# Building the expert-gate one-hots: work split between the vector, scalar and pool engines, and where the vector engine reads the choices

A Trainium2 kernel in raw Bass, reviewed for correctness before it was run.

## The reference

~~~python
import jax, jax.numpy as jnp
from jax import lax
import numpy as np
D_MODEL = 1024
BATCH = 1
SEQ = 128
DEPTH = 2
DEC_BATCH = 1
DEC_SEQ = 512
PAST_LEN = 128
GRID_W = 64
CHUNK = 128
D_MIX = D_MODEL
D_GMLP = D_MIX // 2
D_MLSTM = D_MIX - D_GMLP
H_GMLP = 4
H_MLSTM = 4
DH = D_MLSTM // H_MLSTM
CONV_K = 3
N_KEYS = 128
N_EXPERTS = N_KEYS * N_KEYS
PEER_HEADS = 8
PEER_TOPK = 16
D_KEY = 256
D_HALF = D_KEY // 2
N_GATES = 4 * H_MLSTM
D_IN = 2 * D_GMLP + 4 * D_MLSTM + N_GATES
SPLITS = [D_GMLP, 2 * D_GMLP, 2 * D_GMLP + 2 * D_MLSTM, 2 * D_GMLP + 3 * D_MLSTM, 2 * D_GMLP + 4 * D_MLSTM]
EPS = 1e-6
kernel_name = 'hybrid_gmlp_mlstm_peer_diffusion_step'
def rmsnorm(x, w=None):
    xf = x.astype(jnp.float32)
    y = xf * lax.rsqrt(jnp.mean(xf * xf, axis=-1, keepdims=True) + EPS)
    if w is not None:
        y = y * w.astype(jnp.float32)
    return y.astype(x.dtype)
def modulation(cond, w_mod, b_mod):
    m = jax.nn.silu(cond) @ w_mod + b_mod
    return jnp.split(m[:, None, :], 6, axis=-1)
def conv_ctx(x, w):
    S = x.shape[1]
    xp = jnp.pad(x, ((0, 0), (1, 1), (0, 0)))
    return sum(xp[:, j:j + S] * w[1, j] for j in range(CONV_K))
def conv_grid(x, w):
    B, S, C = x.shape
    rows = S // GRID_W
    xp = jnp.pad(x.reshape(B, rows, GRID_W, C), ((0, 0), (1, 1), (1, 1), (0, 0)))
    y = sum(xp[:, i:i + rows, j:j + GRID_W] * w[i, j] for i in range(CONV_K) for j in range(CONV_K))
    return y.reshape(B, S, C)
def chunk_gmlp(u, v, w_s, b_s):
    B, S, _ = u.shape
    nc = S // CHUNK
    vh = rmsnorm(v.reshape(B, S, H_GMLP, D_GMLP // H_GMLP)).reshape(B, nc, CHUNK, H_GMLP, D_GMLP // H_GMLP)
    mixed = jnp.einsum('hts,bcshd->bcthd', w_s, vh) + b_s.T[:, :, None]
    return u * mixed.reshape(B, S, D_GMLP)
def mlstm_scan(q, k, v, ig, lf, C0, n0, m0):
    B, H, S, _ = q.shape
    nc = S // CHUNK
    def to_chunks(a):
        return jnp.moveaxis(a.reshape(B, H, nc, CHUNK, *a.shape[3:]), 2, 0)
    xs = (to_chunks(q), to_chunks(k), to_chunks(v), to_chunks(ig), to_chunks(lf))
    causal = jnp.tril(jnp.ones((CHUNK, CHUNK), dtype=bool))
    def step(carry, inp):
        C, n, m = carry
        qc, kc, vc, ic, fc = inp
        b = jnp.cumsum(fc, axis=-1)
        dmat = jnp.where(causal, b[..., :, None] - b[..., None, :] + ic[..., None, :], -jnp.inf)
        prior = b + m[..., None]
        m_t = jnp.maximum(prior, jnp.max(dmat, axis=-1))
        w_intra = jnp.exp(dmat - m_t[..., None])
        w_prior = jnp.exp(prior - m_t)
        s = jnp.einsum('bhtd,bhsd->bhts', qc, kc) * w_intra
        num = w_prior[..., None] * jnp.einsum('bhtd,bhde->bhte', qc, C) + jnp.einsum('bhts,bhse->bhte', s, vc)
        den = w_prior * jnp.einsum('bhtd,bhd->bht', qc, n) + jnp.sum(s, axis=-1)
        h = num / jnp.maximum(jnp.abs(den), jnp.exp(-m_t))[..., None]
        bL = b[..., -1]
        log_end = bL[..., None] - b + ic
        m_new = jnp.maximum(bL + m, jnp.max(log_end, axis=-1))
        w_end = jnp.exp(log_end - m_new[..., None])
        decay = jnp.exp(bL + m - m_new)
        C_new = decay[..., None, None] * C + jnp.einsum('bhs,bhsd,bhse->bhde', w_end, kc, vc)
        n_new = decay[..., None] * n + jnp.einsum('bhs,bhsd->bhd', w_end, kc)
        return (C_new, n_new, m_new), h
    init = (C0.astype(jnp.float32), n0.astype(jnp.float32), m0.astype(jnp.float32))
    (C, n, m), hs = lax.scan(step, init, xs)
    return jnp.moveaxis(hs, 0, 2).reshape(B, H, S, DH), C, n, m
def token_mixers(h, conv_fn, C0, n0, m0, w_in, b_gate, conv_w, w_s, b_s, norm_w, w_out):
    B, S, _ = h.shape
    u, vs, qk, v, o, g = jnp.split(h @ w_in, SPLITS, axis=-1)
    y_a = chunk_gmlp(u, vs, w_s, b_s)
    q, k = jnp.split(jax.nn.silu(conv_fn(qk, conv_w)), 2, axis=-1)
    def heads(a):
        return a.reshape(B, S, H_MLSTM, DH).transpose(0, 2, 1, 3).astype(jnp.float32)
    q, k, v = heads(q), heads(k) * (DH ** -0.5), heads(v)
    gates = (g.reshape(B, S, 4, H_MLSTM).astype(jnp.float32) + b_gate.astype(jnp.float32)).transpose(2, 0, 3, 1)
    ig_f, lf_f = gates[0], jax.nn.log_sigmoid(gates[1])
    ig_b, lf_b = gates[2], jax.nn.log_sigmoid(gates[3])
    h_f, Cf, nf, mf = mlstm_scan(q, k, v, ig_f, lf_f, C0[:, 0], n0[:, 0], m0[:, 0])
    rev = lambda a: jnp.flip(a, axis=2)
    h_b, Cb, nb, mb = mlstm_scan(rev(q), rev(k), rev(v), rev(ig_b), rev(lf_b), C0[:, 1], n0[:, 1], m0[:, 1])
    hm = (h_f + rev(h_b)).transpose(0, 2, 1, 3)
    hm = rmsnorm(hm).reshape(B, S, D_MLSTM) * norm_w.astype(jnp.float32)
    y_b = hm.astype(h.dtype) * jax.nn.sigmoid(o)
    out = jnp.concatenate([y_a, y_b], axis=-1) @ w_out
    return out, (jnp.stack([Cf, Cb], axis=1), jnp.stack([nf, nb], axis=1), jnp.stack([mf, mb], axis=1))
def peer(h, w_pq, sub_keys, expert_u, expert_v):
    B, S, D = h.shape
    t = h.reshape(-1, D)
    T = t.shape[0]
    qh = (t @ w_pq).reshape(T, PEER_HEADS, 2, D_HALF).astype(jnp.float32)
    scores = jnp.einsum('thpd,hpkd->thpk', qh, sub_keys.astype(jnp.float32))
    s_top, i_top = lax.top_k(scores, PEER_TOPK)
    cand = s_top[:, :, 0, :, None] + s_top[:, :, 1, None, :]
    cand_idx = i_top[:, :, 0, :, None] * N_KEYS + i_top[:, :, 1, None, :]
    best, pos = lax.top_k(cand.reshape(T, PEER_HEADS, -1), PEER_TOPK)
    idx = jnp.take_along_axis(cand_idx.reshape(T, PEER_HEADS, -1), pos, axis=-1)
    gate = jax.nn.softmax(best, axis=-1).astype(h.dtype)
    def block(args):
        tb, ib, gb = args
        act = jax.nn.gelu(jnp.einsum('td,thkd->thk', tb, expert_u[ib]))
        return jnp.einsum('thk,thkd->td', gb * act, expert_v[ib])
    nb = T // CHUNK
    out = lax.map(block, (t.reshape(nb, CHUNK, D), idx.reshape(nb, CHUNK, PEER_HEADS, PEER_TOPK),
                          gate.reshape(nb, CHUNK, PEER_HEADS, PEER_TOPK)))
    return out.reshape(B, S, D)
def layer(x, mod, conv_fn, C0, n0, m0, w_in, b_gate, conv_w, w_s, b_s, norm_w, w_out,
          peer_wq, peer_keys, peer_u, peer_v):
    sh1, sc1, g1, sh2, sc2, g2 = mod
    hin = rmsnorm(x) * (1 + sc1) + sh1
    mix, state = token_mixers(hin, conv_fn, C0, n0, m0, w_in, b_gate, conv_w, w_s, b_s, norm_w, w_out)
    x = x + g1 * mix
    hin = rmsnorm(x) * (1 + sc2) + sh2
    x = x + g2 * peer(hin, peer_wq, peer_keys, peer_u, peer_v)
    return x, state
def setup_inputs(seed: int = 0) -> dict:
    key = jax.random.key(seed)
    ks = jax.random.split(key, 24)
    nrm = lambda k, shape, s: s * jax.random.normal(k, shape, jnp.float32)
    f_off = jnp.linspace(3.0, 6.0, H_MLSTM)
    z_off = jnp.zeros((H_MLSTM,), jnp.float32)
    gate_off = jnp.stack([z_off, f_off, z_off, f_off])
    return {
        'x_prompt': nrm(ks[0], (BATCH, SEQ, D_MODEL), 1.0),
        'x_sample': nrm(ks[1], (DEC_BATCH, DEC_SEQ, D_MODEL), 1.0),
        'state_C': nrm(ks[2], (DEC_BATCH, DEPTH, 2, H_MLSTM, DH, DH), DH ** -0.5),
        'state_n': nrm(ks[3], (DEC_BATCH, DEPTH, 2, H_MLSTM, DH), 1.0),
        'state_m': nrm(ks[4], (DEC_BATCH, DEPTH, 2, H_MLSTM), 0.5),
        'c': nrm(ks[5], (DEC_BATCH, D_MODEL), 1.0),
        'c_ctx': nrm(ks[6], (D_MODEL,), 1.0),
        'w_mod': nrm(ks[7], (DEPTH, D_MODEL, 6 * D_MODEL), 0.5 * D_MODEL ** -0.5),
        'b_mod': nrm(ks[8], (DEPTH, 6 * D_MODEL), 0.02),
        'w_in': nrm(ks[9], (DEPTH, D_MODEL, D_IN), D_MODEL ** -0.5),
        'b_gate': gate_off[None] + nrm(ks[10], (DEPTH, 4, H_MLSTM), 0.1),
        'conv_w': nrm(ks[11], (DEPTH, CONV_K, CONV_K, 2 * D_MLSTM), 0.3),
        'w_s': nrm(ks[12], (DEPTH, H_GMLP, CHUNK, CHUNK), CHUNK ** -0.5),
        'b_s': 1.0 + nrm(ks[13], (DEPTH, H_GMLP, CHUNK), 0.1),
        'mlstm_norm_w': 1.0 + nrm(ks[14], (DEPTH, D_MLSTM), 0.05),
        'w_out': nrm(ks[15], (DEPTH, D_MIX, D_MODEL), D_MIX ** -0.5),
        'peer_wq': nrm(ks[16], (DEPTH, D_MODEL, PEER_HEADS * D_KEY), D_MODEL ** -0.5),
        'peer_keys': nrm(ks[17], (DEPTH, PEER_HEADS, 2, N_KEYS, D_HALF), D_HALF ** -0.5),
        'peer_u': nrm(ks[18], (DEPTH, N_EXPERTS, D_MODEL), D_MODEL ** -0.5),
        'peer_v': nrm(ks[19], (DEPTH, N_EXPERTS, D_MODEL), 0.5),
        'final_norm_w': 1.0 + nrm(ks[20], (D_MODEL,), 0.05),
    }
def reference(x_prompt, x_sample, state_C, state_n, state_m, c, c_ctx, w_mod, b_mod, w_in, b_gate,
              conv_w, w_s, b_s, mlstm_norm_w, w_out, peer_wq, peer_keys, peer_u, peer_v, final_norm_w):
    B = x_prompt.shape[0]
    zC = jnp.zeros((B, 2, H_MLSTM, DH, DH), jnp.float32)
    zn = jnp.zeros((B, 2, H_MLSTM, DH), jnp.float32)
    zm = jnp.zeros((B, 2, H_MLSTM), jnp.float32)
    xp, xs = x_prompt, x_sample
    new_C, new_n, new_m = [], [], []
    for l in range(DEPTH):
        params = (w_in[l], b_gate[l], conv_w[l], w_s[l], b_s[l], mlstm_norm_w[l], w_out[l],
                  peer_wq[l], peer_keys[l], peer_u[l], peer_v[l])
        mod_ctx = modulation(c_ctx[None], w_mod[l], b_mod[l])
        mod_lat = modulation(c, w_mod[l], b_mod[l])
        xp, (Cl, nl, ml) = layer(xp, mod_ctx, conv_ctx, zC, zn, zm, *params)
        xs, _ = layer(xs, mod_lat, conv_grid, state_C[:, l], state_n[:, l], state_m[:, l], *params)
        new_C.append(Cl)
        new_n.append(nl)
        new_m.append(ml)
    y_prompt = rmsnorm(xp, final_norm_w)
    y_sample = rmsnorm(xs, final_norm_w)
    new_state_C = jnp.stack(new_C, axis=1).astype(x_prompt.dtype)
    new_state_n = jnp.stack(new_n, axis=1).astype(x_prompt.dtype)
    new_state_m = jnp.stack(new_m, axis=1).astype(x_prompt.dtype)
    return (y_prompt, y_sample, new_state_C, new_state_n, new_state_m)
_drawn_inputs = setup_inputs
def setup_inputs(seed=0):
    import zlib
    import numpy as np
    out = dict(_drawn_inputs(seed))
    spreads = {}
    factors = {'state_C': 4.438, 'state_n': 4.2, 'state_m': 6.365, 'mlstm_norm_w': 4.339}
    for name, (base, spread) in spreads.items():
        noise = np.random.default_rng([zlib.crc32(name.encode()), seed]).standard_normal(out[name].shape)
        drawn = base * np.exp(spread * noise) if base else spread * noise
        out[name] = __import__('jax').numpy.asarray(drawn.astype(out[name].dtype))
    for name, factor in factors.items():
        out[name] = (out[name] * factor).astype(out[name].dtype)
    return out
~~~

## The kernel before

This version passed the check below.

Parts that the change does not touch are left out, as marked.

~~~python
from contextlib import ExitStack
import concourse.bass as bass
from concourse import mybir
F32 = mybir.dt.float32
U32 = mybir.dt.uint32
ALU = mybir.AluOpType
ACT = mybir.ActivationFunctionType
AX = mybir.AxisListType
P = 128
D = 1024
KD = D // P
SAMPLE_TILES = 4
TILES = SAMPLE_TILES + 1
CTX = TILES - 1
T = TILES * P
NS = SAMPLE_TILES * P
DEPTH = 2
GRID_W = 64
HEADS = 4
DH = 128
R = 2 * HEADS
ROWS = 64
D_G = 512
D_IN = 2 * D_G + 4 * D_G + 4 * HEADS
N_KEYS = 128
N_EXPERTS = N_KEYS * N_KEYS
PH = 8
TOPK = 16
EPS = 1e-6
LOWEST = -3.0e38
DENSE = 3
ND = DENSE * P
GATHERED = (3, 4)
XB, XA = 32, 16
X0 = XB + XA
NX = ND - X0
PARTS, SHARES = P // XB, P // XA
MOVED = 2 * P - X0
USLOTS, VSLOTS = 8, 8
OCT = 8
BLOCKS = 6
KEPT = NX // BLOCKS
GW = NX - KEPT
BY_BLOCK = KEPT // OCT
FIRST_AT, NEXT_AT = 0, 24
SLOTS = 80
HIDDEN = TOPK - P // SHARES
BUNITS = P // PARTS // TOPK
ROUNDS = (0, 1, 1 + BUNITS, 1 + BUNITS + PH, 1 + BUNITS + 2 * PH)
UNITS = ROUNDS[-1]
STEADY, BY_STEP = 18, 4
HOTS = 3
BY_SCALAR = (4, 5, 4, 5)
BY_POOL = (2, 2, 2, 1)
HEAVY = (30, 32, 34, 36)
def up_to(n, share):
    return sum(share[m % 4] for m in range(n))
BY_VECTOR = [2 + OCT - BY_SCALAR[m] - BY_POOL[m] for m in range(4)]
def gathered_done(j):
    begun = HIDDEN + BY_STEP * max(0, min(j, STEADY) - 1)
    steps = range(STEADY, N_KEYS - 1)
    load = lambda s: 2 if s - NEXT_AT in HEAVY else 5
    return begun + (2 * UNITS * TOPK - HIDDEN - BY_STEP * (STEADY - 1)) * sum(load(s) for s in steps if s < j) // sum(load(s) for s in steps)
def rows_before(u, k):
    return u * TOPK + k - HIDDEN
def gathered_op(q):
    p, r = (q + TOPK) // (2 * TOPK), (q + TOPK) % (2 * TOPK)
    if p == 0:
        return "dot", 0, r - TOPK
    if p == UNITS:
        return "add", UNITS - 1, r
    if r == 0 or (r % 2 and r < 2 * TOPK - 1):
        return "dot", p, (r + 1) // 2
    return "add", p - 1, (r - 1) // 2
VA = DH + 1
class Lane:
    def __init__(self, eng, own):
        self.eng, self.own, self.sent, self.settled = eng, own, {}, {}
    def do(self, ins, sem=None):
# ... lines 80 to 88 left out
def build(nc, io):
    ctx = ExitStack()
    cleared, made = [], {}
    def sb(name, shape, dt=F32):
        return ctx.enter_context(nc.sbuf_tensor(name, shape, dt))
    def sem(name):
        if name not in made:
            made[name] = ctx.enter_context(nc.semaphore(name))
            cleared.append(made[name])
        return made[name]
    with ctx:
# ... lines 100 to 124 left out
        spare = sb("spare", [P, 2])
        iota_k = sb("iota_k", [P, N_KEYS])
        gate_rows = nc.dram_tensor("gate_rows", (2 * DEPTH, 2 * D), F32, kind="Internal").ap()
        gate_dram = nc.dram_tensor("expert_gates", (N_KEYS // 2, P, 2 * GW), F32, kind="Internal").ap()
        late_rows = nc.dram_tensor("late_rows", (2, P, D), F32, kind="Internal").ap()
        ctx_scores = nc.dram_tensor("context_scores", (P, 2 * D), F32, kind="Internal").ap()
        part_sums = nc.dram_tensor("part_sums", (2, P, D), F32, kind="Internal").ap()
        share_idx = nc.dram_tensor("share_experts", (XA, P), U32, kind="Internal").ap()
        share_gate = nc.dram_tensor("share_gates", (XA, P), F32, kind="Internal").ap()
        minus_m = nc.dram_tensor("minus_m_rows", (DEPTH * R, T), F32, kind="Internal").ap()
        part_rows = nc.dram_tensor("part_rows", (X0, D), F32, kind="Internal").ap()
# ... lines 136 to 138 left out
        ps = ctx.enter_context(nc.psum_tensor("ps", [P, 8, 512], F32))
# ... lines 140 to 179 left out
        gate_b = carve(kn_area, 0, 2, D)
        keys_t = carve(kn_area, 0, 2 * PH, N_KEYS)
        def rows(i):
            return gates_area[0:ROWS, i * T:(i + 1) * T]
# ... lines 184 to 189 left out
        NB_ = len(GATHERED)
# ... lines 191 to 200 left out
        eq_a = y_nat[:, 0:3, :]
        gate_s = [carve(big, 5120 + n * N_KEYS * KEPT, N_KEYS, KEPT) for n in range(2)]
        hot1 = carve(big, 21504, HOTS, OCT, P)
        hot2 = carve(big, 21504 + HOTS * OCT * P, HOTS, OCT, P)
        choice_t = carve(gates_area, 4 * T, 2, 3 * P)
        sc_b = carve(big, 27648, 2, 2 * PH, P)
        sc_4 = h_t[:, :, ND:T]
# ... lines 208 to 244 left out
        NB = DEPTH * 6
        NQ = D // 4
# ... lines 247 to 249 left out
        s_gu = [ctx.enter_context(nc.semaphore(f"u_row_{k}")) for k in range(USLOTS)]
        s_gv = [ctx.enter_context(nc.semaphore(f"v_row_{k}")) for k in range(VSLOTS)]
        TAIL = GATHERED + (2, 1, 0)
        for l in range(DEPTH):
            L = slice(l, l + 1)
# ... lines 255 to 336 left out
            JO = [0, 4, 1, 5, 2, 6, 3, 7]
            UO = (0, 3, 1, 2, CTX)
            NQK = 3 if first else 4
            U_DONE = (1, 2, 4, 6, 7)
            NPROJ = 4 * TILES
# ... lines 342 to 347 left out
            def mix_sync(sp):
# ... lines 349 to 366 left out
                sp.dma_start(bst[:, :], of("b_st", "a p h -> p (a h)")).then_inc(s_load, 16)
                sp.dma_start(normw, of("mlstm_norm_w", "a n -> a n").broadcast_to([P, D_G])).then_inc(s_load, 16)
                if first:
                    for j in range(3, 10):
# ... lines 371 to 385 left out
                sp.dma_start(gate1_b.rearrange("p c d -> p (c d)"),
                             gate_rows[2 * l:2 * l + 1].broadcast_to([P, 2 * D])).then_inc(s_grl, 16)
                sp.wait_ge(s_sc, HEADS)
                sp.wait_ge(s_kt, TILES)
# ... lines 390 to 415 left out
            def mix_tensor(pe):
# ... lines 417 to 476 left out
                pe.wait_ge(s_w[0], 16)
                for n, j in enumerate(JO):
                    if n == 1:
                        pe.wait_ge(s_gb, 3)
# ... lines 481 to 514 left out
                if first:
                    pe.wait_ge(s_gr, 2 * DEPTH)
                for q, row in enumerate((g_a, g_wp, g_em, g_we)):
                    for c in range(TILES):
                        n = (q * TILES + c) * ROWS
                        pe.transpose(ps[:, 4 + n // 512, n % 512:n % 512 + ROWS], row[:, c * P:(c + 1) * P], ident[0:ROWS, 0:ROWS])
                for r in range(R):
                    row = 32 * (r // HEADS) + r % HEADS
                    last = pe.matmul(ps[:, 7, r * TILES:(r + 1) * TILES], ident[0:ROWS, row:row + 1].broadcast_to([ROWS, P]),
                                     small[:, 2, :], start=True, stop=True)
                last.then_inc(s_ct, 1)
# ... lines 526 to 639 left out
            def mix_scalar(act):
# ... lines 641 to 704 left out
                act.dma_start(p_w.rearrange("p r t -> p (r t)"),
                              minus_m[R * l:R * (l + 1), :].rearrange("(o r) t -> o (r t)", o=1).broadcast_to([P, R * T])).then_inc(s_nm, 16)
                if first:
                    mod_rows(10)
# ... lines 709 to 793 left out
            def mix_pool(pool):
                if first:
# ... lines 796 to 802 left out
                    lane.do(pool.iota(iota16[:, :], pattern=[[1, TOPK]], base=0, channel_multiplier=0,
                                      allow_small_or_imprecise_dtypes=True))
                    lane.do(pool.iota(iota_k[:, :], pattern=[[1, N_KEYS]], base=0, channel_multiplier=0,
                                      allow_small_or_imprecise_dtypes=True))
                    lane.settle()
# ... lines 808 to 819 left out
                for n in range(R):
                    h, d = n // 2, n % 2
                    pool.wait_ge(s_e1, n + 1)
                    v = p_w[:, d * HEADS + h, :].rearrange("p (c t) -> p c t", t=P)
                    pool.tensor_tensor(v, v, cap[:, d:d + 1, :].broadcast_to([P, TILES, P]), ALU.add).then_inc(s_e2, 1)
                pool.wait_ge(s_pe, TILES)
                pool.wait_ge(s_cc, 1)
                pool.wait_ge(s_kn, 1)
                if first:
                    pool.wait_ge(s_grow, 16 * 2 * DEPTH)
                for n, c in enumerate(UO):
                    if n >= 2:
                        pool.wait_ge(s_u, n - 1)
                    pool.tensor_tensor(both(wv[n % 2]), v_a[:, c, :, :].unsqueeze(2).broadcast_to([P, HEADS, 2, VA]),
                                       cols[:, 3, c, :].rearrange("p (d h) -> p h d", d=2).unsqueeze(3).broadcast_to([P, HEADS, 2, VA]),
                                       ALU.mult).then_inc(s_wv, 1)
                pool.wait_ge(s_load, 16 * 5)
# ... lines 837 to 839 left out
            def mix_vector(dve):
                lane = Lane(dve, own)
                def mod_columns(j):
                    ll, m = j // 6, j % 6
                    dve.wait_ge(s_mcol, j + 1)
                    for n in range(2):
                        last = dve.scalar_tensor_tensor(
                            out=mod_t[:, ll, 8 * m:8 * m + 8, :].rearrange("p (q s) c -> p s q c", s=2)[:, n],
                            in0=ps[:, 7, n * P:(n + 1) * P].rearrange("p (q c) -> p q c", q=4)[:, :, 0:2],
                            scalar=1.0 if m in (1, 4) else 0.0,
                            in1=bmod_t[:, ll, 8 * m:8 * m + 8].rearrange("p (q s) -> p s q", s=2)[:, n].unsqueeze(2).broadcast_to([P, 4, 2]),
                            op0=ALU.add, op1=ALU.add)
                    last.then_inc(s_mod, 1)
# ... lines 853 to 954 left out
                by_c = lambda row: row.rearrange("p (c t) -> p c t", t=P)
                spread = lambda q: small[:, q, :].unsqueeze(2).broadcast_to([ROWS, TILES, P])
                lane.do(dve.tensor_scalar(g_nm, g_m, -1.0, None, ALU.mult))
                lane.do(dve.tensor_tensor(by_c(g_wp), by_c(g_m), spread(0), ALU.subtract))
# ... lines 959 to 978 left out
                for h in range(HEADS):
                    for d in range(2):
# ... lines 981 to 983 left out
                        v = p_w[:, r, :].rearrange("p (c t) -> p c t", t=P)
                        dve.tensor_tensor(v, v, cols[:, 0, :, r:r + 1].broadcast_to([P, TILES, P]), ALU.add).then_inc(s_e1, 1)
                    dve.wait_ge(s_sc, h + 1)
                    for d in range(2):
# ... lines 988 to 1000 left out
                lane.settle()
                lane.do(dve.tensor_tensor(v20, v20, rs2.unsqueeze(2).broadcast_to([P, 20, DH]), ALU.mult), s_vh)
                dve.wait_ge(s_pe, 3 * TILES)
                for h in range(HEADS):
# ... lines 1005 to 1038 left out
                def heads(t, x):
# ... lines 1040 to 1056 left out
                    lane.do(dve.tensor_tensor(h4[:, :, :, 0:DH], h4[:, :, :, 0:DH],
                                              den[:, 1, :].rearrange("p (h d) -> p h d", d=2).unsqueeze(3).broadcast_to([P, 2, 2, DH]), ALU.mult))
                    lane.settle()
                    lane.do(dve.tensor_tensor(hm[:, 2 * x * DH:(2 * x + 2) * DH].rearrange("p (h e) -> p h e", e=DH),
# ... lines 1061 to 1135 left out
            s_ce = sem("choices_copied")
            s_oh = sem("vector_one_hots")
            s_am = sem("scaled_one_hots")
            s_oh2 = sem("pool_one_hots")
            s_f = sem("gates_formed")
            s_fe = sem("gates_evacuated")
            s_gst = [sem(f"gates_stored_{n}") for n in range(2)]
# ... lines 1143 to 1157 left out
            NG = len(GATHERED)
            G0 = GATHERED[0]
            SKIPPED = X0 // OCT
            GROUPS = DENSE * (P // OCT) - SKIPPED
            UNIT = [(i, t, u - ROUNDS[i]) for i, t in enumerate((CTX, G0, CTX, G0)) for u in range(ROUNDS[i], ROUNDS[i + 1])]
# ... lines 1163 to 1166 left out
            def stream(sp, j, par):
                e = bass.ds(l * N_KEYS + j, 1)
                return (lambda: sp.dma_start(u_s[par], io["peer_ut"][e].rearrange("a p (k e) -> p (a k) e", e=P)).then_inc(s_us[par], 16),
                        lambda: sp.dma_start(v_s[par], io["peer_v"].rearrange("(e p) d -> e p d", p=P)[e].rearrange("a p d -> p (a d)")).then_inc(s_vs[par], 16))
            with nc.Block() as block:
                @block.sync
                def _(sp):
# ... lines 1174 to 1191 left out
                    for t in range(XA):
                        sp.dma_start(y_nat[SHARES * t:SHARES * (t + 1), CTX, :],
                                     part_rows[XB + t:XB + t + 1, :].broadcast_to([SHARES, D])).then_inc(s_qr, 16)
                    for part in range(PARTS):
                        sp.dma_start(y_nat[XB * part:XB * (part + 1), G0, :], part_rows[0:XB, :]).then_inc(s_qr, 16)
                    sp.wait_ge(s_s, 4 * PH)
                    sp.dma_start(gate_b.rearrange("p c d -> p (c d)"),
                                 gate_rows[2 * l + 1:2 * l + 2].broadcast_to([P, 2 * D])).then_inc(s_grl, 16)
                    sp.wait_ge(s_sbe, 2 * PH)
                    sp.dma_start(ctx_scores.rearrange("p (g k) -> p g k", k=P), sc_b[:, 1, :, :]).then_inc(s_qs, 16)
# ... lines 1202 to 1225 left out
                    scores_of(2, 0, 1)
                    with sp.Fori(0, N_KEYS // 4 - 1) as m:
                        for n in range(4):
                            scores_of(3 + 4 * m + n, 1 - n % 2, 2 + 4 * m + n)
                            if n % 2 == 0:
                                gates_of(2 + 2 * m + n // 2, n // 2)
                            values_of(2 + 4 * m + n, n % 2, 1 + 4 * m + n)
                    scores_of(N_KEYS - 1, 1, N_KEYS - 2)
                    values_of(N_KEYS - 2, 0, N_KEYS - 3)
                    values_of(N_KEYS - 1, 1, N_KEYS - 2)
                    if not final:
                        next_weights(sp, l + 1)
                        sp.wait_ge(s_wg, (8 if first else 4) * 16)
                    else:
                        sp.dma_start(fw, io["final_norm_w"].broadcast_to([P, D])).then_inc(s_in, 16)
                        for n, t in enumerate(TAIL):
                            sp.wait_ge(s_xn, normed + n + 1)
                            dst = io["y_prompt"][0] if t == CTX else io["y_sample"][0, t * P:(t + 1) * P, :]
# ... lines 1244 to 1246 left out
                def _(pe):
# ... lines 1248 to 1296 left out
                        if g >= 1:
                            f = g - 1
                            pe.wait_ge(s_qe, 2 * PH + f + 1)
                            if f >= 2:
                                pe.wait_ge(s_sbe, f - 1)
                            for t in range(NG):
                                last = pe.matmul(ps[:, 6 + f % 2, t * P:(t + 1) * P], q_r[:, f % 2, t * P:(t + 1) * P],
                                                 keys_t[:, f, :], start=True, stop=True)
                            last.then_inc(s_s, 1)
                    pe.wait_ge(s_top, PH)
                    pe.wait_ge(s_sbe, 2 * PH)
                    def choices(i):
                        for q, src in enumerate((exp_i1, exp_i2, exp_gate)):
                            last = pe.transpose(ps[:, 6 + i % 2, q * P:(q + 1) * P], src[:, i, :], ident[:, :])
                        last.then_inc(s_ft, 1)
                    pe.wait_ge(s_rk, 1)
                    choices(0)
                    for n in range(GROUPS):
                        i, g = (n + SKIPPED) // 16, (n + SKIPPED) % 16
                        if g == 8 and i + 1 < DENSE:
                            choices(i + 1)
                        pe.wait_ge(s_oh, up_to(n + 1, BY_VECTOR))
                        pe.wait_ge(s_am, up_to(n + 1, BY_SCALAR))
                        pe.wait_ge(s_oh2, up_to(n + 1, BY_POOL))
                        if n >= 2:
                            pe.wait_ge(s_fe, n - 1)
                        for tt in range(OCT):
                            last = pe.matmul(pair(n % 2)[:, tt * P:(tt + 1) * P], hot2[:, n % HOTS, tt, :], hot1[:, n % HOTS, tt, :],
                                             start=True, stop=True)
                        last.then_inc(s_f, 1)
                    def scores(par, u_count, free):
                        pe.wait_ge(s_us[par], u_count)
                        if free is not None:
                            pe.wait_ge(s_ge, free)
                        for k in range(KD):
                            last = pe.matmul(ps[:, 6 + par, 0:NX], u_s[par][:, k, :], h_t[:, k, X0:ND], start=(k == 0), stop=(k == KD - 1))
                        last.then_inc(s_a, 1)
                    def products(par, v_count, ready, first=False, last_step=False):
                        pe.wait_ge(s_vs[par], v_count)
                        pe.wait_ge(s_h, ready)
                        for n in range(2):
                            last = pe.matmul(ps[:, 4 + n, :], h_s[par][:, MOVED:NX], v_s[par][:, n * 512:(n + 1) * 512],
                                             start=first, stop=False, skip_group_check=True)
                        if last_step:
                            last.then_inc(s_fin, 1)
# ... lines 1342 to 1351 left out
                    products(0, 16, 1, first=True)
                    with pe.Fori(0, N_KEYS // 2 - 1) as m:
                        scores(0, 16 * (m + 2), 2 * m + 1)
                        products(1, 16 * (m + 1), 2 * m + 2)
                        scores(1, 16 * (m + 2), 2 * m + 2)
                        products(0, 16 * (m + 2), 2 * m + 3)
                    products(1, 16 * (N_KEYS // 2), N_KEYS, last_step=True)
                    pe.wait_ge(s_qr, 16 * (XA + PARTS + 4))
                    for n in range(2):
# ... lines 1361 to 1371 left out
                def _(act):
# ... lines 1373 to 1393 left out
                            act.wait_ge(s_s, 2 * PH + g)
                            act.activation(sc_b[:, :, g - 1, :], ps[:, 6 + (g - 1) % 2, 0:NG * P].rearrange("p (t k) -> p t k", k=P), ACT.Copy).then_inc(s_sbe, 1)
                    act.wait_ge(s_sbe, 2 * PH)
                    act.activation(sc_4, sc_b[:, 0, :, :].rearrange("p (k a) b -> p k (a b)", a=2), ACT.Copy).then_inc(s_sbe, 1)
                    act.wait_ge(s_b7, 1)
                    act.activation(exp_gate[:, 0:DENSE, :], gate_xa, ACT.Exp).then_inc(s_e7, 1)
                    def choices(i):
                        act.wait_ge(s_ft, i + 1)
                        act.activation(choice_t[:, i % 2, :], ps[:, 6 + i % 2, 0:3 * P], ACT.Copy).then_inc(s_ce, 1)
                    def evacuate(n):
                        b, g = n // BY_BLOCK, n % BY_BLOCK
                        if b >= 2:
                            act.wait_ge(s_gst[b % 2], 16 * (b // 2))
                        act.wait_ge(s_f, n + 1)
                        act.activation(gate_s[b % 2][:, :, OCT * g:OCT * (g + 1)], pair(n % 2).rearrange("p (t j) -> p j t", j=P),
                                       ACT.Copy).then_inc(s_fe, 1)
                    choices(0)
                    for n in range(GROUPS):
                        i, g = (n + SKIPPED) // 16, (n + SKIPPED) % 16
                        if g == 10 and i + 1 < DENSE:
                            choices(i + 1)
                        act.wait_ge(s_oh, up_to(n, BY_VECTOR) + 1)
                        for tt in range(BY_SCALAR[n % 4]):
                            t = 2 * P + OCT * g + tt
                            act.activation(hot1[:, n % HOTS, tt, :], hot1[:, n % HOTS, tt, :], ACT.Identity,
                                           scale=choice_t[:, i % 2, t:t + 1]).then_inc(s_am, 1)
                        if n >= 1:
                            evacuate(n - 1)
                    evacuate(GROUPS - 1)
                    act.wait_ge(s_fe, GROUPS)
                    def gelu(j, par):
                        act.wait_ge(s_a, j + 1)
                        if j >= 2:
                            act.wait_ge(s_h, j - 1)
                        act.activation(gelu_s[par], ps[:, 6 + par, 0:NX], ACT.Gelu_apprx_tanh).then_inc(s_ge, 1)
                    for j in range(N_KEYS):
                        gelu(j, j % 2)
                        if j == FIRST_AT + 7:
                            act.wait_ge(s_tv, 2 * PH)
                            act.dma_start(sc_4, ctx_scores.rearrange("p (k n) -> p k n", k=KD)).then_inc(s_csl, 16)
                        if j == FIRST_AT + 11:
                            act.wait_ge(s_b7, 2)
                            act.activation(exp_gate[:, G0:G0 + 1, :], gate_x4, ACT.Exp).then_inc(s_e7, 1)
# ... lines 1437 to 1476 left out
                def _(dve):
# ... lines 1478 to 1515 left out
                    def ranks_of_slots(pos, row, col, rowf, colf):
                        tail, wide = pos.bitcast(F32), row.bitcast(F32)
                        lane.settle()
                        lane.do(dve.tensor_scalar(row, pos, 3, None, ALU.logical_shift_right))
# ... lines 1520 to 1523 left out
                        lane.settle()
                        lane.do(dve.scalar_tensor_tensor(out=tail, in0=rowf, scalar=9.0, in1=colf, op0=ALU.is_equal, op1=ALU.mult))
                        lane.do(dve.tensor_scalar(wide, rowf, 1.0, 8.0, ALU.is_equal, ALU.mult))
                        lane.settle()
                        lane.do(dve.tensor_scalar(rowf, rowf, -1.0, 0.0, ALU.add, ALU.max))
                        lane.do(dve.tensor_tensor(colf, colf, tail, ALU.subtract))
                        lane.settle()
                        lane.do(dve.tensor_tensor(rowf, rowf, tail, ALU.add))
                        lane.do(dve.tensor_tensor(colf, colf, wide, ALU.add))
                        lane.settle()
                    def compare(u, eq, ranks):
                        s, half, x = u // 4, u // 2 % 2, u % 2
                        lane.do(dve.tensor_tensor(by_ranks(eq[:, u % 3, :]),
                                                  ranks[x][:, s, half * 64:half * 64 + 64].unsqueeze(2).broadcast_to([P, 64, TOPK]),
                                                  iota16[:, :].unsqueeze(1).broadcast_to([P, 64, TOPK]), ALU.is_equal), s_eq)
                    def resolve(u, count, t0, eq):
                        s, half, x = u // 4, u // 2 % 2, u % 2
# ... lines 1541 to 1545 left out
                    def shift(t0, t1, gate_x):
                        v = by_head(exp_gate[:, t0:t1, :])
                        lane.do(dve.tensor_tensor(by_head(gate_x), v, v[:, :, 0:1].broadcast_to([P, (t1 - t0) * PH, TOPK]), ALU.subtract), s_b7)
                    def softmax(t0, t1, count):
                        v = by_head(exp_gate[:, t0:t1, :])
# ... lines 1551 to 1555 left out
                        lane.settle()
                        lane.do(dve.tensor_tensor(v, v, sm.unsqueeze(2).broadcast_to([P, (t1 - t0) * PH, TOPK]), ALU.mult))
                        lane.settle()
                    def expert_rows(tile, flat):
                        lane.do(dve.scalar_tensor_tensor(out=flat, in0=exp_i1[:, tile, :], scalar=float(N_KEYS), in1=exp_i2[:, tile, :],
                                                         op0=ALU.mult, op1=ALU.add))
                        lane.settle()
# ... lines 1563 to 1599 left out
                    def keys_of_slots(rank, x, keys, eq, dst, h0, h1):
                        v = keys.rearrange("p t (h x) a -> p (t h) x a", x=2)
                        n = (h1 - h0) * TOPK
                        for a in range(TOPK):
                            lane.do(dve.scalar_tensor_tensor(
                                out=eq[:, 0:n * TOPK].rearrange("p (h k a) -> p h k a", k=TOPK, a=TOPK)[:, :, :, a],
                                in0=rank[:, 0, h0 * TOPK:h1 * TOPK].rearrange("p (h k) -> p h k", k=TOPK), scalar=float(a),
                                in1=v[:, h0:h1, x, a:a + 1].broadcast_to([P, h1 - h0, TOPK]), op0=ALU.is_equal, op1=ALU.mult))
                        lane.settle()
                        lane.do(dve.tensor_reduce(dst[:, h0 * TOPK:h1 * TOPK], eq[:, 0:n * TOPK].rearrange("p (s a) -> p s a", a=TOPK),
                                                  AX.X, ALU.add))
                        lane.settle()
                    def first_half(h, top, index, src, dst):
                        first_max(h, top, src)
                        cut_first(h, top, src, dst)
                        first_index(h, top, index, src)
                    def second_half(h, top, index, dst):
                        second_max(h, top, dst)
                        dve.engine_nop().then_inc(s_tv, 1)
                        second_index(h, top, index, dst)
                    src_4 = lambda h: (lambda x, t: sc_4[:, h, x * P:(x + 1) * P])
                    dst_4 = lambda x, t: cut_4[:, x, :]
                    dve.wait_ge(s_s, 4 * PH)
                    for n in range(GROUPS):
                        i, g = (n + SKIPPED) // 16, (n + SKIPPED) % 16
                        if n == 0 or g == 0:
                            dve.wait_ge(s_ce, i + 1)
                        if n >= HOTS:
                            dve.wait_ge(s_f, n + 1 - HOTS)
                        some = BY_SCALAR[n % 4]
                        dve.tensor_tensor(hot1[:, n % HOTS, 0:some, :], iota_k[:, :].unsqueeze(1).broadcast_to([P, some, N_KEYS]),
                                          choice_t[:, i % 2, OCT * g:OCT * g + some].unsqueeze(2).broadcast_to([P, some, N_KEYS]),
                                          ALU.is_equal).then_inc(s_oh, 1)
                        dve.tensor_tensor(hot2[:, n % HOTS, :, :], iota_k[:, :].unsqueeze(1).broadcast_to([P, OCT, N_KEYS]),
                                          choice_t[:, i % 2, P + OCT * g:P + OCT * (g + 1)].unsqueeze(2).broadcast_to([P, OCT, N_KEYS]),
                                          ALU.is_equal).then_inc(s_oh, 1)
                        for tt in range(some, OCT - BY_POOL[n % 4]):
                            t = OCT * g + tt
                            dve.tensor_scalar(hot1[:, n % HOTS, tt, :], iota_k[:, :], choice_t[:, i % 2, t:t + 1],
                                              choice_t[:, i % 2, 2 * P + t:2 * P + t + 1], ALU.is_equal, ALU.mult).then_inc(s_oh, 1)
                    def weigh(j, par, past):
                        by_block = lambda v: v[:, 0:GW].rearrange("p (b t) -> p b t", t=KEPT)
                        dve.wait_ge(s_ge, j + 1)
                        dve.wait_ge(s_gs[j // 2 % 2], 16 * (j // 4 + 1))
                        if past is not None:
                            dve.wait_ge(s_g2, past)
                        dve.tensor_tensor(by_block(h_s[par]), by_block(gelu_s[par]),
                                          g_s[j // 2 % 2].rearrange("p (b s t) -> p b s t", s=2, t=KEPT)[:, :, par, :], ALU.mult)
                        dve.tensor_tensor(h_s[par][:, GW:NX], gelu_s[par][:, GW:NX], gate_s[1][:, j, :], ALU.mult).then_inc(s_h, 1)
                    dve.wait_ge(s_sbe, 2 * PH + 1)
                    dve.wait_ge(s_f, GROUPS)
                    dve.wait_ge(s_qd, 16 * (2 * PARTS + 2))
                    for h in range(2):
                        first_half(h, top_4, index_4, src_4(h), dst_4)
                        second_half(h, top_4, index_4, dst_4)
                    def dot(u, k):
                        tile, at = UNIT[u][1], k % USLOTS
                        dve.wait_ge(s_gu[at], 16 * landed(u, k, USLOTS))
                        dve.tensor_tensor_reduce(out=u_ring[at], in0=u_ring[at], in1=y_nat[:, tile, :],
                                                 scale=1.0, scalar=0.0, op0=ALU.mult, op1=ALU.add,
                                                 accum_out=act_c[:, k:k + 1]).then_inc(s_dot, 1)
# ... lines 1661 to 1765 left out
                    dve.wait_ge(s_grl, 32)
                    for j in range(N_KEYS):
                        weigh(j, j % 2, j - 1 if j >= 2 else None)
                        choose_first(j - FIRST_AT)
# ... lines 1770 to 1782 left out
                    dve.tensor_tensor(y_turned[:, 4:8, X0:2 * P].rearrange("p (b n) t -> p b n t", n=2),
                                      ps[:, 2:4, 0:2 * MOVED].rearrange("p b (n t) -> p b n t", t=MOVED),
                                      mod[:, 44:48, 0:1].rearrange("p (b n) c -> p b n c", n=2).broadcast_to([P, 2, 2, MOVED]),
                                      ALU.mult).then_inc(s_yc, 1)
                    for n in range(NG):
# ... lines 1788 to 1797 left out
                def _(pool):
                    mix_pool(pool)
                    def pairs(h, top, cand):
                        n = cand.shape[1]
                        one, two = top[:, :, 2 * h, :], top[:, :, 2 * h + 1, :]
                        pool.tensor_tensor(cand[:, :, h, 0:16], one[:, :, 0:1].broadcast_to([P, n, 16]), two, ALU.add).then_inc(s_cd, 1)
                        pool.tensor_tensor(cand[:, :, h, 16:72].rearrange("p t (a b) -> p t a b", b=8),
                                           one[:, :, 1:8].unsqueeze(3).broadcast_to([P, n, 7, 8]),
                                           two[:, :, 0:8].unsqueeze(2).broadcast_to([P, n, 7, 8]), ALU.add).then_inc(s_cd, 1)
                        pool.tensor_tensor(cand[:, :, h, 72:80], one[:, :, 8:16], two[:, :, 0:1].broadcast_to([P, n, 8]), ALU.add).then_inc(s_cd, 1)
                    def keys_of_ranks(u, count, eq, top_if):
                        s, half, x = u // 4, u // 2 % 2, u % 2
                        pool.wait_ge(s_eq, count)
                        v = eq[:, u % 3, :].rearrange("p (h a b) -> p h a b", h=4, b=TOPK)
                        key = top_if[:, s, 8 * half + x:8 * half + 8:2, :]
                        pool.tensor_tensor(v, v, key.unsqueeze(2).broadcast_to([P, 4, TOPK, TOPK]), ALU.mult).then_inc(s_pm, 1)
                    for h in range(PH):
                        pool.wait_ge(s_tv, h + 1)
                        pairs(h, top_va, cand_a)
                    for u in range(4 * DENSE):
                        keys_of_ranks(u, u + 1, eq_a, top_ifa)
                    pool.wait_ge(s_s, 4 * PH)
                    for n in range(GROUPS):
                        i, g = (n + SKIPPED) // 16, (n + SKIPPED) % 16
                        if n == 0 or g == 0:
                            pool.wait_ge(s_ce, i + 1)
                        if n >= HOTS:
                            pool.wait_ge(s_f, n + 1 - HOTS)
                        for tt in range(OCT - BY_POOL[n % 4], OCT):
                            t = OCT * g + tt
                            pool.tensor_scalar(hot1[:, n % HOTS, tt, :], iota_k[:, :], choice_t[:, i % 2, t:t + 1],
                                               choice_t[:, i % 2, 2 * P + t:2 * P + t + 1], ALU.is_equal, ALU.mult).then_inc(s_oh2, 1)
                    def rows_at(u, k):
                        i, tile, h = UNIT[u]
                        if i == 0:
                            return a_idx[:, k - HIDDEN:k - HIDDEN + 1]
                        at = slice(h * TOPK + k, h * TOPK + k + 1)
                        return part_idx[:, 0, at] if i == 1 else exp_idx[:, GATHERED[i - 2], at]
                    def u_row(n):
                        u, k = (n + HIDDEN) // TOPK, (n + HIDDEN) % TOPK
                        if n >= USLOTS:
                            pool.wait_ge(s_dot, n - USLOTS + 1)
                        pool.indirect_dma_start(
                            out=u_ring[k % USLOTS], out_offset=None, in_=io["peer_u"][:, :],
                            in_offset=bass.IndirectOffsetOnAxis(ap=rows_at(u, k), axis=0),
                        ).then_inc(s_gu[k % USLOTS], 16)
                    def v_row(n):
                        u, k = (n + HIDDEN) // TOPK, (n + HIDDEN) % TOPK
                        if n >= VSLOTS:
                            past = n - VSLOTS
                            pool.wait_ge(s_ax, UNIT[(past + HIDDEN) // TOPK][0] + 1 + past + 1)
                        pool.indirect_dma_start(
                            out=v_ring[:, k % VSLOTS, :], out_offset=None, in_=io["peer_v"][:, :],
# ... lines 1851 to 1856 left out
                    pool.wait_ge(s_sbe, 2 * PH + 1)
                    pool.wait_ge(s_f, GROUPS)
                    for q in range(HIDDEN, 2 * TOPK * UNITS):
                        kind, u, k = gathered_op(q)
# ... lines 1861 to 1896 left out
def kernel(**inputs):
# ... lines 1898 to 1911 left out
    arrays = {
# ... lines 1913 to 1921 left out
        "w_out": a["w_out"], "peer_wq": a["peer_wq"],
        "keys_t": a["peer_keys"].reshape(DEPTH, 2 * PH, N_KEYS, DH).transpose(0, 3, 1, 2),
        "peer_u": a["peer_u"].reshape(DEPTH * N_EXPERTS, D), "peer_v": a["peer_v"].reshape(DEPTH * N_EXPERTS, D),
        "peer_ut": a["peer_u"].reshape(DEPTH * N_KEYS, N_KEYS, KD, P).transpose(0, 3, 2, 1).reshape(DEPTH * N_KEYS, P, D),
        "final_norm_w": a["final_norm_w"].reshape(1, D),
    }
# ... lines 1928 to 1933 left out
    io = {k: nc.dram_tensor(f"in_{k}", v.shape, mybir.dt.from_np(v.dtype), kind="ExternalInput").ap() for k, v in arrays.items()}
    io.update({k: nc.dram_tensor(f"out_{k}", s, F32, kind="ExternalOutput").ap() for k, s in outs.items()})
# ... lines 1936 to 1941 left out
~~~

## The change

For every group of eight tokens the kernel builds two one-hot matrices from the chosen sub-key indices, scales the first by the gate, and multiplies them on the tensor engine into the expert-gate table. The change has the vector engine write both matrices with two wide compares that read the transposed indices straight from PSUM instead of the SBUF copy. The gate multiply is then shared: the scalar engine scales the first three or four tokens in place, and the pool engine scales the rest with one wide multiply. Semaphore counts become two vector increments and one pool increment per group.

~~~diff
--- before.py
+++ after.py
@@ -49,14 +49,12 @@
 ROUNDS = (0, 1, 1 + BUNITS, 1 + BUNITS + PH, 1 + BUNITS + 2 * PH)
 UNITS = ROUNDS[-1]
 STEADY, BY_STEP = 18, 4
 HOTS = 3
-BY_SCALAR = (4, 5, 4, 5)
-BY_POOL = (2, 2, 2, 1)
+BY_SCALAR = (4, 3, 4, 3)
 HEAVY = (30, 32, 34, 36)
 def up_to(n, share):
     return sum(share[m % 4] for m in range(n))
-BY_VECTOR = [2 + OCT - BY_SCALAR[m] - BY_POOL[m] for m in range(4)]
 def gathered_done(j):
     begun = HIDDEN + BY_STEP * max(0, min(j, STEADY) - 1)
     steps = range(STEADY, N_KEYS - 1)
     load = lambda s: 2 if s - NEXT_AT in HEAVY else 5
@@ -1314,11 +1312,11 @@
                     for n in range(GROUPS):
                         i, g = (n + SKIPPED) // 16, (n + SKIPPED) % 16
                         if g == 8 and i + 1 < DENSE:
                             choices(i + 1)
-                        pe.wait_ge(s_oh, up_to(n + 1, BY_VECTOR))
+                        pe.wait_ge(s_oh, 2 * n + 2)
                         pe.wait_ge(s_am, up_to(n + 1, BY_SCALAR))
-                        pe.wait_ge(s_oh2, up_to(n + 1, BY_POOL))
+                        pe.wait_ge(s_oh2, n + 1)
                         if n >= 2:
                             pe.wait_ge(s_fe, n - 1)
                         for tt in range(OCT):
                             last = pe.matmul(pair(n % 2)[:, tt * P:(tt + 1) * P], hot2[:, n % HOTS, tt, :], hot1[:, n % HOTS, tt, :],
@@ -1411,9 +1409,9 @@
                     for n in range(GROUPS):
                         i, g = (n + SKIPPED) // 16, (n + SKIPPED) % 16
                         if g == 10 and i + 1 < DENSE:
                             choices(i + 1)
-                        act.wait_ge(s_oh, up_to(n, BY_VECTOR) + 1)
+                        act.wait_ge(s_oh, 2 * n + 1)
                         for tt in range(BY_SCALAR[n % 4]):
                             t = 2 * P + OCT * g + tt
                             act.activation(hot1[:, n % HOTS, tt, :], hot1[:, n % HOTS, tt, :], ACT.Identity,
                                            scale=choice_t[:, i % 2, t:t + 1]).then_inc(s_am, 1)
@@ -1625,19 +1623,13 @@
                         if n == 0 or g == 0:
                             dve.wait_ge(s_ce, i + 1)
                         if n >= HOTS:
                             dve.wait_ge(s_f, n + 1 - HOTS)
-                        some = BY_SCALAR[n % 4]
-                        dve.tensor_tensor(hot1[:, n % HOTS, 0:some, :], iota_k[:, :].unsqueeze(1).broadcast_to([P, some, N_KEYS]),
-                                          choice_t[:, i % 2, OCT * g:OCT * g + some].unsqueeze(2).broadcast_to([P, some, N_KEYS]),
-                                          ALU.is_equal).then_inc(s_oh, 1)
-                        dve.tensor_tensor(hot2[:, n % HOTS, :, :], iota_k[:, :].unsqueeze(1).broadcast_to([P, OCT, N_KEYS]),
-                                          choice_t[:, i % 2, P + OCT * g:P + OCT * (g + 1)].unsqueeze(2).broadcast_to([P, OCT, N_KEYS]),
-                                          ALU.is_equal).then_inc(s_oh, 1)
-                        for tt in range(some, OCT - BY_POOL[n % 4]):
-                            t = OCT * g + tt
-                            dve.tensor_scalar(hot1[:, n % HOTS, tt, :], iota_k[:, :], choice_t[:, i % 2, t:t + 1],
-                                              choice_t[:, i % 2, 2 * P + t:2 * P + t + 1], ALU.is_equal, ALU.mult).then_inc(s_oh, 1)
+                        wide = [P, OCT, N_KEYS]
+                        for q, hot in enumerate((hot1, hot2)):
+                            dve.tensor_tensor(hot[:, n % HOTS, :, :], iota_k[:, :].unsqueeze(1).broadcast_to(wide),
+                                              ps[:, 6 + i % 2, q * P + OCT * g:q * P + OCT * (g + 1)].unsqueeze(2).broadcast_to(wide),
+                                              ALU.is_equal).then_inc(s_oh, 1)
                     def weigh(j, par, past):
                         by_block = lambda v: v[:, 0:GW].rearrange("p (b t) -> p b t", t=KEPT)
                         dve.wait_ge(s_ge, j + 1)
                         dve.wait_ge(s_gs[j // 2 % 2], 16 * (j // 4 + 1))
@@ -1820,14 +1812,13 @@
                     for n in range(GROUPS):
                         i, g = (n + SKIPPED) // 16, (n + SKIPPED) % 16
                         if n == 0 or g == 0:
                             pool.wait_ge(s_ce, i + 1)
-                        if n >= HOTS:
-                            pool.wait_ge(s_f, n + 1 - HOTS)
-                        for tt in range(OCT - BY_POOL[n % 4], OCT):
-                            t = OCT * g + tt
-                            pool.tensor_scalar(hot1[:, n % HOTS, tt, :], iota_k[:, :], choice_t[:, i % 2, t:t + 1],
-                                               choice_t[:, i % 2, 2 * P + t:2 * P + t + 1], ALU.is_equal, ALU.mult).then_inc(s_oh2, 1)
+                        some = BY_SCALAR[n % 4]
+                        rest = hot1[:, n % HOTS, some:OCT, :]
+                        pool.wait_ge(s_oh, 2 * n + 1)
+                        pool.tensor_tensor(rest, rest, choice_t[:, i % 2, 2 * P + OCT * g + some:2 * P + OCT * (g + 1)].unsqueeze(2)
+                                           .broadcast_to([P, OCT - some, N_KEYS]), ALU.mult).then_inc(s_oh2, 1)
                     def rows_at(u, k):
                         i, tile, h = UNIT[u]
                         if i == 0:
                             return a_idx[:, k - HIDDEN:k - HIDDEN + 1]
~~~

## The check

The check is the build for the chip, then a run in the instruction-level simulator with its race detector on. The run must end, and the outputs must be finite and agree with the reference within bounds. The ways it can end:

A. it passes
B. a data race: two accesses to the same memory (SBUF, PSUM or DRAM) that nothing orders, a PSUM bank conflict among them
C. a semaphore race: a wait that different increments can meet, or an increment or clear that is not ordered with a wait and can change what the wait sees
D. deadlock or hang: instructions wait on each other for ever, whether the build finds the cycle, the simulator stops, or the run times out
E. NaN or inf turns up in an output or on the way
F. wrong values: finite, but they differ from the reference by more than the check allows
G. a read of memory that was never written or still holds another tile's data, or an access out of bounds
H. the build refuses the kernel: no space, an operand or instruction that the hardware rules do not allow, or a check of the builder such as low-precision accumulation
I. the chip stops the program with an error

## The review, before the run

Constants: `X0` = 48, so `SKIPPED` = 6 and `GROUPS` = 42. Tile i covers n = 0..9, 10..25 and 26..41. `choices(0)` precedes the loop. PE issues `choices(1)` at n=2 and `choices(2)` at n=18. ACT copies them at n=4 and n=20.

**PSUM banks 6 and 7.** This area deserves the least trust, because the choices must now stay in PSUM until the last compare of their tile.
- Write before read: PE increments `s_ft`, ACT waits for it and copies, and `s_ce` releases DVE at `if n == 0 or g == 0`. The ACT copy of a bank is therefore finished before DVE reads that bank, so the two reads cannot collide.
- Tile 0 reads bank 6 while PE writes and ACT reads bank 7 for tile 1. These are different banks.
- Bank 6 is rewritten by `choices(2)` at n=18. PE has by then passed `pe.wait_ge(s_oh, 2 * n + 2)` for n=17, that is 36. Tile 0's last compare brings `s_oh` to 20, so those reads are over.
- While `choices(2)` is written and copied, DVE can only be in tile 1, on bank 7. It enters tile 2 at n=26 after `s_ce` reaches 3.
- `scores(0, …)` and `scores(1, …)` write banks 6 and 7 later in PE order, after the wait for 84, which is every compare.
- The definition of `pair` is not shown, but `pair(n % 2)` cannot include bank 6 or 7. In the passing version the group 2 product would have overwritten `choices(1)`, and the group 18 product `choices(2)`, before ACT copied them, and nothing orders the group 3 and group 19 products with those copies.

**hot1 slots (three deep).**
- DVE rewrites slot n%3 after `dve.wait_ge(s_f, n + 1 - HOTS)`, which means the product of group n-3 is complete. PE started that product only after `s_oh`, `s_am` and `s_oh2` for that group.
- ACT waits for `2 * n + 1`, and so does Pool. The loop emits hot1 before hot2, so increment 2n+1 is the hot1 write of group n.
- ACT touches `[0, some)` and Pool touches `[some, OCT)`; the bytes are disjoint.
- Pool no longer waits on `s_f`. Its `s_oh` wait covers this, since DVE waited on `s_f` before that compare.
- hot2 is written only by DVE and read only by PE, under `2 * n + 2`.

**choice_t.** Buffer 0 is overwritten by ACT at n=20, after `s_ft` reaches 3. PE sent that after passing `s_oh2 >= 18`, so Pool's tile 0 multiplies are finished. ACT's own scalings are covered by the `s_am` waits.

**Counts.** `s_oh` gets 2 per group, 84 in all. `s_oh2` gets 1 per group, 42 in all, against waits for n+1. `s_am` follows `up_to(n + 1, BY_SCALAR)` with (4,3,4,3), and ACT's loop uses the same tuple. Each of these has one incrementing engine, in order, so no other increment can meet a wait. No visible use of `BY_VECTOR` or `BY_POOL` remains.

**Progress.** DVE waits for PE only three groups back. ACT and Pool wait for DVE's current group, and PE waits for all three. Evacuation trails by one group while PE needs `s_fe >= n - 1`. DVE at n=10 needs `s_ce` = 2, which ACT supplies at n=4. There is no cycle.

**Operands.** Each compare has one PSUM input and one SBUF input. The Trainium skill's PSUM page allows VectorE at most one PSUM tensor input, so this is legal. All PSUM accesses are 4-byte. Pool reads `choice_t` in SBUF and never PSUM. All operands start at partition 0. Shapes agree: [P, 8, 128] for the compares and [P, 4 or 5, 128] for Pool.

**Indices and numerics.** `q * P + OCT * g` matches the transpose layout: q=0 is i1, q=1 is i2, and the gate is at 2P. The old copy was a plain fp32 Copy, so the compared values are the same. One or zero times the gate gives what the fused compare and multiply gave. All 384 columns on 128 partitions are written before they are read.

What remains is hidden code: an unseen use of a removed name or of the old `s_oh` total.

A 93%, B 3%, C 1%, D 1%, E 0%, F 1%, G 0%, H 1%, I 0%.
Forecast: A.

## The result

The version passed the check. It also gave the right result on a Trainium2 chip.

## An earlier try

An earlier version of this change failed with a data race:

~~~text
PsumBankConflict: PSUM bank conflict (core 0): Activation READ(ps) and the earlier DVE READ(ps) both use PSUM bank 6, partitions 0-31, and nothing orders them: the earlier instruction is DVE instruction #889 and engine Activation is only synchronized with DVE instructions through #883. Two engines may not access one 2048-byte PSUM bank within the same 32-partition quadrant at the same time, reads included and whether or not their bytes overlap (here partitions 0-127 on DVE and 0-127 on Activation): the bank is one single-ported RAM per partition and the hardware does not arbitrate. On trn2 the NEFF runs to completion and NRT reports TRAINIUM_NC_ERROR_TYPE_PSUM_COLLISION (NRT_EXEC_COMPLETED_WITH_ERR, code 1004), a colliding read can return corrupted data and a colliding Activation or DVE write is mostly dropped; measured for every pairing of a PE write, an Activation read or write and a DVE read or write in one block, clean across quadrants and across banks. Order the two with a semaphore wait, or put them on different banks. (neuron-cc's scheduler fences such pairs, in a pass concourse does not run; Tile serializes the accesses to each PSUM bank.)
[cut]
~~~

From that version to this one:

~~~diff
--- before.py
+++ after.py
@@ -1615,19 +1615,19 @@
                         second_max(h, top, dst)
                         dve.engine_nop().then_inc(s_tv, 1)
                         second_index(h, top, index, dst)
                     src_4 = lambda h: (lambda x, t: sc_4[:, h, x * P:(x + 1) * P])
                     dst_4 = lambda x, t: cut_4[:, x, :]
                     dve.wait_ge(s_s, 4 * PH)
                     for n in range(GROUPS):
                         i, g = (n + SKIPPED) // 16, (n + SKIPPED) % 16
                         if n == 0 or g == 0:
-                            dve.wait_ge(s_ft, i + 1)
+                            dve.wait_ge(s_ce, i + 1)
                         if n >= HOTS:
                             dve.wait_ge(s_f, n + 1 - HOTS)
                         wide = [P, OCT, N_KEYS]
                         for q, hot in enumerate((hot1, hot2)):
                             dve.tensor_tensor(hot[:, n % HOTS, :, :], iota_k[:, :].unsqueeze(1).broadcast_to(wide),
                                               ps[:, 6 + i % 2, q * P + OCT * g:q * P + OCT * (g + 1)].unsqueeze(2).broadcast_to(wide),
                                               ALU.is_equal).then_inc(s_oh, 1)
                     def weigh(j, par, past):
                         by_block = lambda v: v[:, 0:GW].rearrange("p (b t) -> p b t", t=KEPT)
~~~

## Why

**The copy and the compares share a bank.** The changed vector loop reads the choices from `ps[:, 6 + i % 2, ...]`, the same bank that the scalar engine copies with `act.activation(choice_t[:, i % 2, :], ps[:, 6 + i % 2, 0:3 * P], ACT.Copy)`. Both are reads, but two engines may not be in one PSUM bank and quadrant together. What keeps them apart is `dve.wait_ge(s_ce, i + 1)`: `s_ce` is raised by the copy itself, so the copy of tile i has completed before the first compare of tile i.

The earlier try decides this place. It waited for `s_ft`, which says only that the transposes have landed. The scalar engine waits for the same `s_ft` value, so at tile 0 both readers were released by the same count. The tool stopped with a conflict on "PSUM bank 6" between "Activation READ(ps) and the earlier DVE READ(ps)". The one printed difference to the passing version is that wait.

By count, the slip could bite only at tile 0. Tile 1 begins at n=10, where the vector engine also waits for `s_f` 8. The tensor engine's group 7 needs the `s_am` total through group 7, and the scalar engine issues `choices(1)` at n=4, before those scalings. Tile 2 begins at n=26 with `s_f` 24, and its copy is issued at n=20. So `s_f` already orders tiles 1 and 2. The tool names no trip. Bank 6 serves tiles 0 and 2, so it fits tile 0.

**Using bank 6 again.** The tensor engine issues `choices(2)` at n=18, after `pe.wait_ge(s_oh, 2 * n + 2)` for n=17 asked for 36. The last compare of tile 0 makes the total 20. The scalar copy follows through `s_ft` 3, so it is ordered behind those compares too. The vector engine enters tile 2 only at `s_ce` 3. The waits for `s_am` and `s_oh2` of group 17 imply the same order, since those increments follow that group's hot1 compare. Had nothing ordered the tensor engine behind the compares, the transposes could have replaced indices still being read (not run).

**The three hot1 writers.** The vector engine writes all eight tokens of a slot. The scalar engine then scales `[0, some)` and Pool `rest = hot1[:, n % HOTS, some:OCT, :]`. Both wait for `2 * n + 1`, which is the hot1 write because the loop runs over `(hot1, hot2)` in that order. With the order reversed, that count would mean hot2 and the scalings could meet the compare (not run).

Pool lost its own wait on `s_f`. The vector engine passes `s_f >= n + 1 - HOTS` before its compare of group n, so Pool's `s_oh` wait carries that order.

**choice_t.** The scalar engine reads as `scale` what its own copy wrote. The order runs through the vector engine: copy, `s_ce`, compare, `s_oh`, scaling. Pool waits for `s_ce` directly. Buffer 0 is overwritten at n=20 after `s_ft` 3, which the tensor engine raised after seeing `s_oh2` 18, so Pool's multiplies for n=0 to 9 are done.

**Counts and values.** `s_oh` reaches 84 and `s_oh2` reaches 42 over 42 groups, and the tensor engine's last waits ask for exactly these. The compared indices are the PSUM values from which `choice_t` is copied. The gate multiply acts on zeros and ones.

**What the evidence does not settle.** Of the orders above, only the `s_ce` wait was tested by a failing version. The others rest on the code and on the passing run. Nothing shown tells whether the change is faster.

## On a chip

The version also gave the right result on a Trainium2 chip, so no failure there is left to explain. A simulator pass means that the race detector found no unordered bank accesses in that run, but it does not show the chip's timing; the tool message and the skill's PSUM page say that the hardware does not arbitrate a collision, which can return corrupted reads. How often the earlier try would have collided on a chip is not shown.

## The review in hindsight

The forecast was right. The step that decided it is the first bullet on banks 6 and 7: "The ACT copy of a bank is therefore finished before DVE reads that bank, so the two reads cannot collide." It treated two reads as a hazard and named `s_ce` as what separates them, which is exactly where the earlier try had failed.

The second useful step was following bank 6 to its rewrite at n=18, with 36 against 20. That closed the longer lifetime which the change gives to the PSUM copy of the choices.

At least one order was left unstated. The scalar engine uses `choice_t` as `scale` after writing it itself, and the review covers only the later overwrite of that buffer. The path is copy, `s_ce`, compare, `s_oh`, scaling, so the omission does no harm here.

## What to carry to other kernels

When a reader is moved from an SBUF copy to the PSUM source, check it against the engine that makes the copy as well as against the writer: two reads of one bank and 32-partition quadrant by different engines also conflict if nothing orders them. A semaphore that says only that the data has landed does not order two readers that both wait for it; check that one reader is ordered behind the other's completion, or that they use different banks or quadrants. Then check the next write of that bank against the new, later last read.
